# A change to a kernel

A Trainium2 kernel in raw Bass. Each change is traced through the code before it is run; then its result is given, and at the end why.

## The inputs

From the reference program:

~~~python
D_MODEL = 1024
BATCH = 1
SEQ = 1024
DEPTH = 2
DEC_BATCH = 1
DEC_SEQ = 32
PAST_LEN = 512
CHUNK = 64
QBLOCK = 128
N_A = DEPTH // 2
N_B = DEPTH - N_A
H_A = 8
DK_A = D_MODEL // (2 * H_A)
DV_A = D_MODEL // H_A
QK_A = H_A * DK_A
V_A = H_A * DV_A
IN_A = 2 * QK_A + 2 * V_A + 2 * H_A
H_B = 8
HD_B = D_MODEL // (2 * H_B)
K_B = H_B * 2 * HD_B
V_B = H_B * 2 * HD_B
Q_B = H_B * 2 * HD_B
D_FF = 4 * D_MODEL
EPS = 1e-6
NEG_INF = -1e30
kernel_name = 'yoco_mlstm_diffattn_stream_step'
_drawn_inputs = setup_inputs
def setup_inputs(seed: int = 0) -> dict:
    key = jax.random.key(seed)
    ks = jax.random.split(key, 32)
    def nrm(k, shape, scale):
        return jax.random.normal(k, shape, jnp.float32) * scale
    return {
        'x_prompt': nrm(ks[0], (BATCH, SEQ, D_MODEL), 1.0),
        'x_sample': nrm(ks[1], (DEC_BATCH, DEC_SEQ, D_MODEL), 1.0),
        'cache_k': nrm(ks[2], (DEC_BATCH, PAST_LEN, H_B, 2, HD_B), 1.0),
        'cache_v': nrm(ks[3], (DEC_BATCH, PAST_LEN, H_B, 2 * HD_B), 1.0),
        'state_c': nrm(ks[4], (N_A, DEC_BATCH, H_A, DK_A, DV_A), 0.5),
        'state_n': nrm(ks[5], (N_A, DEC_BATCH, H_A, DK_A), 0.5),
        'state_m': nrm(ks[6], (N_A, DEC_BATCH, H_A), 1.0),
        'w_in_a': nrm(ks[7], (N_A, D_MODEL, IN_A), D_MODEL ** -0.5),
        'b_i_a': nrm(ks[8], (N_A, H_A), 0.1),
        'b_f_a': 3.0 + nrm(ks[9], (N_A, H_A), 0.5),
        'g_h_a': 1.0 + nrm(ks[10], (N_A, V_A), 0.02),
        'w_out_a': nrm(ks[11], (N_A, V_A, D_MODEL), V_A ** -0.5),
        'g_kv': 1.0 + nrm(ks[12], (D_MODEL,), 0.02),
        'w_kv': nrm(ks[13], (D_MODEL, K_B + V_B), D_MODEL ** -0.5),
        'w_q_b': nrm(ks[14], (N_B, D_MODEL, Q_B), D_MODEL ** -0.5),
        'lambda_q1': nrm(ks[15], (N_B, HD_B), 0.1),
        'lambda_k1': nrm(ks[16], (N_B, HD_B), 0.1),
        'lambda_q2': nrm(ks[17], (N_B, HD_B), 0.1),
        'lambda_k2': nrm(ks[18], (N_B, HD_B), 0.1),
        'g_sub_b': 1.0 + nrm(ks[19], (N_B, V_B), 0.02),
        'w_o_b': nrm(ks[20], (N_B, V_B, D_MODEL), V_B ** -0.5),
        'g_mix_pre': 1.0 + nrm(ks[21], (DEPTH, D_MODEL), 0.02),
        'g_mix_post': 1.0 + nrm(ks[22], (DEPTH, D_MODEL), 0.02),
        'g_ffn_pre': 1.0 + nrm(ks[23], (DEPTH, D_MODEL), 0.02),
        'g_ffn_post': 1.0 + nrm(ks[24], (DEPTH, D_MODEL), 0.02),
        'w_up': nrm(ks[25], (DEPTH, D_MODEL, D_FF), D_MODEL ** -0.5),
        'w_down': nrm(ks[26], (DEPTH, D_FF, D_MODEL), D_FF ** -0.5),
    }
def setup_inputs(seed=0):
    import zlib
    import numpy as np
    out = dict(_drawn_inputs(seed))
    spreads = {}
    factors = {'g_h_a': 3.607,
     'g_kv': 2.857,
     'lambda_k2': 3.9,
     'g_sub_b': 5.544,
     'g_mix_post': 2.903,
     'g_ffn_pre': 3.21,
     'g_ffn_post': 3.373}
    for name, (base, spread) in spreads.items():
        noise = np.random.default_rng([zlib.crc32(name.encode()), seed]).standard_normal(out[name].shape)
        drawn = base * np.exp(spread * noise) if base else spread * noise
        out[name] = __import__('jax').numpy.asarray(drawn.astype(out[name].dtype))
    for name, factor in factors.items():
        out[name] = (out[name] * factor).astype(out[name].dtype)
    return out
~~~

## The kernel

This version passes the check below. Parts that the changes do not touch are left out, as marked.

~~~python
from contextlib import ExitStack
import math
import concourse.bass as bass
from concourse import mybir
F32 = mybir.dt.float32
F32R = mybir.dt.float32r
ALU = mybir.AluOpType
ACT = mybir.ActivationFunctionType
AX = mybir.AxisListType.X
P = 128
D = 1024
KB = D // P
SEQ, DEC = 1024, 32
T = SEQ + DEC
NG = 3
G = T // NG
# ... lines 17 to 21 left out
NCH = NT + 1
# ... lines 23 to 46 left out
RING = 6
# ... lines 48 to 50 left out
def stream_step(nc, x_prompt, x_sample, cache_k, cache_v, state_c, state_n, state_m, w_in, b_i, b_f, g_h, w_out,
# ... lines 52 to 54 left out
    with ExitStack() as ctx:
# ... lines 56 to 58 left out
        def sem(name):
            if name not in sems:
                sems[name] = ctx.enter_context(nc.semaphore(name))
            return sems[name]
        X = sb("X", [P, KB, T])
        XH = sb("XH", [P, KB, T], F32R)
        XL = sb("XL", [P, KB, T], F32R)
        WR = sb("WR", [P, 2, D])
        WH = sb("WH", [P, 2, D], F32R)
        WL = sb("WL", [P, 2, D], F32R)
        RB = sb("RB", [P, T])
        STG = sb("STG", [P, 2, T])
        SQ = sb("SQ", [P, T])
# ... lines 72 to 76 left out
        half = sb("half", [P, NCH])
# ... lines 78 to 98 left out
        Y = sb("Y", [P, KB, T])
        rows = Y
        XG = Y[:, :, :].rearrange("p k t -> p (k t)")[:, 0:2 * D].rearrange("p (j b t) -> p j b t", j=2, b=KB)
        with ExitStack() as sc:
            with ExitStack() as under:
                OUTB = sb("OUTB", [P, 4, D], F32, under)
            HH = sb("HH", [P, 4, T], F32R, sc)
            HL = sb("HL", [P, 4, T], F32R, sc)
            with ExitStack() as under:
                OUTA = sb("OUTA", [P, 3, D], F32, under)
            MT = sb("MT", [P, 2, G], F32, sc)
            M2 = sb("M2", [P, 2, G], F32, sc)
        with ExitStack() as sc:
# ... lines 112 to 117 left out
            XT = sb("XT", [P, 4, D], F32, sc)
# ... lines 119 to 131 left out
            mask = sb("mask", [P, LC], F32, sc)
        SN = SQ[:, 0:H * DV].rearrange("p (h e) -> p h e", h=H)
        with ExitStack() as sc:
            OG = sb("OG", [P, 4, T], F32, sc)
        PS = ctx.enter_context(nc.psum_tensor("PS", [P, 8, 512], F32))
        def gcol(name, k):
            j = GAINS.index(name) * KB
# ... lines 139 to 152 stand in the diff
        block = ctx.enter_context(nc.Block())
        w_in2, w_out2 = w_in[0], w_out[0]
        def weight_cols(w, c):
            return w[:, bass.ds(c * P, P)].rearrange("(k p) n -> p k n", p=P)
        def barrier(e, n):
            e.drain().then_inc(sem("phase"), 1)
            e.wait_ge(sem("phase"), 4 * n)
        PHASES = ["load"]
        WEIGHTS_AT = 5
        class Chunk:
            def __init__(self, i, m):
                self.n, self.par, self.half = 2 * i + m, m % 2, i + m // 2
                self.sample = isinstance(i, int) and self.n == NT
                self.L = DEC if self.sample else LC
                self.f = slice(0, self.L)
                self.cols = slice(SEQ, T) if self.sample else bass.ds(self.n * LC, LC)
# ... lines 169 to 176 left out
        class Tile:
            def __init__(self, q, m):
# ... lines 179 to 188 left out
                self.f = slice(0, self.L)
# ... lines 190 to 213 left out
                return P1[self.f, self.par, 0:self.keys]
        FILL = (2, 3, 4, 5, 6, 7)
        TAKE = (4, 6, 8)
        OUT_ROUND = (6, 7, 8)
        ATT_SET = 8
        PH = {n: i + 1 for i, n in enumerate(PHASES)}
# ... lines 220 to 225 stand in the diff
        def pieces(g):
            return [(3 * g + p, g * G + p * P, min(P, G - p * P)) for p in range(3)]
        class Items:
            def __init__(self, name):
                self.b, self.mlp = BOUNDS[name], name in MLP_BOUND
                if self.mlp:
# ... lines 232 to 235 left out
                self.first = 0 if self.mlp else 12
                self.per = 8 if self.mlp else 4
# ... lines 238 to 244 left out
            def steps(self, i):
                i -= self.first
                js = [i - 11] if self.mlp else [2 * i - 10, 2 * i - 9]
# ... lines 248 to 250 left out
            def at(self, n):
                return self.first + (n if self.mlp else n // 2)
        @block.sync
        def _(sp):
# ... lines 255 to 263 left out
            for s in range(2):
                sp.dma_start(WR[:, s, :].rearrange("p (k n) -> p k n", k=KB),
                             weight_cols(w_in2, s)).then_inc(sem(f"w_in{s}"), 16)
# ... lines 267 to 276 left out
            def load(w, s, src, k=KB):
                sp.wait_ge(sem("w_lo"), w - 1)
                sp.dma_start(WR[:, s, :].rearrange("p (k n) -> p k n", k=k), src).then_inc(sem(f"w_in{s}"), 16)
# ... lines 280 to 309 left out
        def _(pe):
            mm_done, bank_free, w_lo = sem("mm_done"), sem("bank_free"), sem("w_lo")
            def three(out, lh, ll, rh, rl, start, stop):
                pe.matmul(out, lh, rh, start=start, stop=False)
                pe.matmul(out, lh, rl, start=False, stop=False)
                return pe.matmul(out, ll, rh, start=False, stop=stop)
            def unit(s, w_count, g0, behind=None):
                pe.wait_ge(w_lo, w_count)
                for g in range(NG):
                    bank = PS[:, 3 * s + g, 0:G]
                    pe.wait_ge(bank_free, g0 + (g + 1))
                    for k in range(KB):
                        ws = slice(k * P, k * P + P)
                        mm = three(bank, WH[:, s, ws], WL[:, s, ws], XH[:, k, grp(g)], XL[:, k, grp(g)],
                                   k == 0, k == KB - 1)
                    mm.then_inc(mm_done, 1)
                    if behind is not None:
                        behind(g)
# ... lines 328 to 331 left out
            def first_pair(u0, g0, split, n=2, behind=None):
                pe.wait_ge(w_lo, u0 + n)
                pe.wait_ge(bank_free, g0 + RING)
                for k in range(KB):
                    pe.wait_ge(sem("x_lo"), KB * SPLITS[split] + k + 1)
                    ws = slice(k * P, k * P + P)
                    for s in range(n):
                        for g in range(NG):
                            mm = three(PS[:, 3 * s + g, 0:G], WH[:, s, ws], WL[:, s, ws], XH[:, k, grp(g)],
                                       XL[:, k, grp(g)], k == 0, k == KB - 1)
                            if k == KB - 1:
                                mm.then_inc(mm_done, 1)
# ... lines 344 to 404 left out
            for g in range(NG):
                pe.wait_ge(sem("x_lo0"), -(-(g + 1) * G // P))
# ... lines 407 to 416 left out
            def turn_in(C):
                pe.wait_ge(sem(f"ch_in{C.par}"), 16 * C.half + 16)
# ... lines 419 to 472 left out
            def fill(C, g):
                s = (C.par + 1) % 2
                pe.wait_ge(w_lo, C.n + (FILL0 + 1))
                pe.wait_ge(bank_free, 3 * C.n + (RING + 3 * FILL0 + g))
                for k in range(KB):
                    ws = slice(k * P, k * P + P)
                    mm = three(PS[:, 7, 0:G], WH[:, s, ws], WL[:, s, ws], XH[:, k, grp(g)], XL[:, k, grp(g)],
                               k == 0, k == KB - 1)
                mm.then_inc(mm_done, 1)
# ... lines 482 to 494 left out
            pe.wait_ge(bank_free, RING + 3 * FILL0)
# ... lines 496 to 506 left out
            def out_last(name, u0, g0):
                for u in (2, 3):
                    unit(u % 2, u0 + u + 1, g0 + 3 * u)
                for g in range(NG):
                    for u in range(4, KB):
                        t = 4 * g + u - 4
                        if g == 0:
                            pe.wait_ge(w_lo, u0 + u + 1)
                        pe.wait_ge(bank_free, g0 + 12 + t + 1)
                        for k in range(KB):
# ... lines 517 to 523 stand in the diff
                        mm.then_inc(mm_done, 1)
                        along(name, 4 * t + 4)
# ... lines 526 to 543 stand in the diff
                                spread(name, "y2")
                            if (g, s, k) == (1, 0, 5):
                                x_sums(name, 1)
                            if (g, s, k) == (1, 1, 2):
                                spread(name, "x1")
                        mm.then_inc(mm_done, 1)
                def last_stat(g):
                    if g == 0:
                        x_sums(name, 2)
                    if g == 1:
                        spread(name, "x2")
                if name == "b1":
# ... lines 556 to 562 stand in the diff
                        unit(m % 2, 8 * j + (u0 + m + 1), 36 * j + (g0 + 3 * m))
                    for d in range(4):
                        s = d % 2
                        pe.wait_ge(w_lo, 8 * j + (u0 + 5 + d))
                        for b in range(2):
                            for g in range(NG):
# ... lines 569 to 575 stand in the diff
                                               HH[:, k, grp(g)], HL[:, k, grp(g)], k == 0, k == 3)
                                mm.then_inc(mm_done, 1)
                group(0, True)
                with pe.Fori(1, FFG - 1) as j:
                    group(j)
                j, name = FFG - 1, ("b1", "b3")[l]
                for m in range(4):
                    unit(m % 2, 8 * j + (u0 + m + 1), 36 * j + (g0 + 3 * m))
                for g in range(NG):
                    for d in range(4):
                        for b in range(2):
                            i = 8 * g + 2 * d + b
                            if g == 0 and b == 0:
                                pe.wait_ge(w_lo, 8 * j + (u0 + 5 + d))
                            pe.wait_ge(bank_free, 36 * j + (g0 + 12 + i + 1))
                            for k in range(4):
                                if d == 0 and b == 0:
                                    pe.wait_ge(sem("h_lo"), 12 * j + (96 * l + 3 * k + g + 1))
                                if d < 2:
                                    ws = slice(k * 256 + b * P, k * 256 + b * P + P)
                                    wh, wl = WH[:, d, ws], WL[:, d, ws]
                                else:
                                    wh, wl = (w[:, k, b * P:b * P + P] for w in spare(d - 2, True))
                                mm = three(PS[:, i % 6, 0:G], wh, wl, HH[:, k, grp(g)], HL[:, k, grp(g)], k == 0, k == 3)
                            mm.then_inc(mm_done, 1)
                            along(name, 2 * i + 2)
            boundary("b0", U_MLP0, G_MLP0)
            mlp(0, U_MLP0, G_MLP0)
            boundary("b1", U_KV, G_KV)
            def rows_of(s, v3, first=False):
                pe.wait_ge(bank_free, RING + G_KV + 3 + v3 if first is False else RING + G_KV + 5)
# ... lines 607 to 613 left out
                pe.transpose(PS[0:DEC, 6, 0:P], STG[:, s, SEQ:T], ident[:, :]).then_inc(sem("kv_turned"), 1)
# ... lines 615 to 621 left out
            def att_scores(t, first):
# ... lines 623 to 625 left out
                if t.i == 0:
                    pe.wait_ge(bank_free, 3 * t.h + (RING + G_Q + 3))
# ... lines 628 to 678 left out
            def att_fill(q, t):
# ... lines 680 to 683 left out
                if i0 == 0:
                    pe.wait_ge(sem("kc_in"), t.h + 1)
                    pe.wait_ge(w_lo, 2 * q + (U_Q + t.hp + 2))
                if i0 % 24 == 0:
                    pe.wait_ge(bank_free, 6 * q + (RING + unit0 + g))
                for k in range((i0 % 24) // 3, (i0 % 24) // 3 + 4):
                    ws = slice(k * P, k * P + P)
                    mm = three(PS[:, 7, 0:G], WH[:, s, ws], WL[:, s, ws], XH[:, k, grp(g)], XL[:, k, grp(g)],
                               k == 0, k == KB - 1)
                if i0 % 24 == 12:
                    mm.then_inc(mm_done, 1)
            def att_cache(q, t):
                pe.wait_ge(sem("ck_in"), 32 * q + (16 * t.hp + 16))
                pe.wait_ge(bank_free, 6 * q + (RING + G_Q + 3 * (t.hp + 1)))
# ... lines 698 to 727 left out
            out_last("b2", U_WO, G_WO)
            boundary("b2", U_MLP1, G_MLP1)
            mlp(1, U_MLP1, G_MLP1)
            def out_rows(t):
                L = P if t < NT else DEC
                pe.wait_ge(sem("x_new"), 72 + 8 * (-(-(t * P + L) // G)))
                if t < 3:
                    pe.wait_ge(bank_free, RING + G_MLP1 + 36 * FFG)
# ... lines 736 to 750 left out
        @block.scalar
        def _(act):
            mm_done, bank_free, w_hi = sem("mm_done"), sem("bank_free"), sem("w_hi")
            def split_hi(s, u2, g):
                act.wait_ge(sem(f"w_in{s}"), 16 * u2 + 16)
                if g is not None:
# ... lines 757 to 765 stand in the diff
                    act.activation(RB[:, c], PS[:, 6 + b % 2, 0:c.stop - c.start], ACT.Copy).then_inc(sem("rb"), 1)
            def take_rms(name, what):
                act.wait_ge(sem("tok_spread"), stat(name, what) + 1)
# ... lines 769 to 779 stand in the diff
                act.activation(XH[:, k, grp(g)], X[:, k, grp(g)], ACT.Copy, scale=gcol(pre, k)).then_inc(sem("bx_hi"), 1)
                if k >= 3:
                    act.wait_ge(sem("xq_add"), 21 * b + 7 * g + k - 2)
                act.activation(SQ[:, grp(g)] if k == 0 else STG[:, k % 2, grp(g)], X[:, k, grp(g)], ACT.Square)\
                    .then_inc(sem("squared_x"), 1)
            def last_pass(name, pre, freed, u0, done):
                it = Items(name)
                for i in range(it.first, 24):
                    square(it, i, freed)
                    for n, what in ((10, "y0"), (18, "y1"), (22, "x0")):
                        if i == it.at(n) and (pre or what != "x0"):
                            take_rms(name, what)
                    for j in it.steps(i) if pre else ():
                        x_step(name, j, pre)
                    if pre and i == it.at(18):
                        split_hi(0, u0 // 2, done[0])
                    if pre and i == it.at(20):
                        split_hi(1, u0 // 2, done[1])
# ... lines 798 to 803 stand in the diff
            act.sem_inc(sem("x_cp_a"), 2)
            barrier(act, PH["load"])
            act.wait_ge(sem("gains_turned"), 1)
            act.activation(GN[:, :], PS[:, 7, 0:88], ACT.Copy).then_inc(sem("gains"), 1)
            def weights_hi():
                split_hi(0, 0, None)
                act.wait_ge(sem("wg_in"), 16)
                act.wait_ge(sem("wg_zero"), 2)
                act.activation(WGH[:, :, 0:8], WG[:, :, 0:8], ACT.Copy).then_inc(sem("wg_hi"), 1)
                act.activation(WGH[:, :, 32:40], WG[:, :, 8:16], ACT.Copy).then_inc(sem("wg_hi"), 1)
            def tile(t):
                return (slice(t * P, t * P + P), P) if t < NT else (slice(SEQ, T), DEC)
            def x_tile(t):
# ... lines 817 to 820 left out
                act.activation(SQ[0:L, 0:D], XT[0:L, t % 4, :], ACT.Square, accum_out=TV[0:L, 0, t:t + 1])\
                    .then_inc(sem("x_sumsq"), 1)
                act.wait_ge(sem("x_turned"), t + 1)
                act.activation(X[:, 0:4, c], PS[:, 2 * (t % 2), 0:4 * L].rearrange("p (b t) -> p b t", b=4), ACT.Copy)\
                    .then_inc(sem("x_cp_a"), 1)
            def x_hi(t):
                c, L = tile(t)
                act.wait_ge(sem("x_scaled"), t + 1)
                act.activation(XH[:, :, c], XG[:, t % 2, :, 0:L], ACT.Copy).then_inc(sem("x_hi0"), 1)
# ... lines 830 to 839 left out
            def stored_unit(i, s, n3, dst, sigmoid=False):
                act.wait_ge(bank_free, n3 + (RING + 3))
                if sigmoid:
                    act.activation(STG[:, s, :], STG[:, s, :], ACT.Sigmoid).then_inc(sem("o_sig"), 1)
# ... lines 844 to 895 left out
            def chunk_in(C):
                act.wait_ge(sem("c_turned"), C.n + 1)
                act.activation(KN[C.f, :], PS[C.f, 6, :], ACT.Copy, scale=K_SCALE).then_inc(sem("c_kn"), 1)
# ... lines 899 to 905 left out
            def chunk_out(C):
                act.wait_ge(sem("c_num"), C.n + 1)
                act.wait_ge(sem("c_hT"), C.n + 1)
                for a in range(2):
                    act.activation(HN[C.f, a:6:2, :], PS[C.f, a, 0:3 * (DV + 1)].rearrange("p (h e) -> p h e", h=3)[:, :, 0:DV],
                                   ACT.Copy).then_inc(sem("c_hn"), 1)
                for a in range(2):
                    act.activation(HN[C.f, 6 + a, :], PS[C.f, 2 + 3 * a, 0:DV], ACT.Copy).then_inc(sem("c_hn"), 1)
# ... lines 914 to 916 left out
                for a in range(2):
                    act.activation(C.number(2)[:, 6 + a:7 + a], PS[C.f, 2 + 3 * a, DV:DV + 1], ACT.Copy).then_inc(sem("c_qn"), 1)
                act.wait_ge(sem("c_hn"), 4 * C.n + 8)
                act.activation(SN[C.f, :, :], HN[C.f, :, :], ACT.Square).then_inc(sem("c_sn"), 1)
# ... lines 921 to 961 left out
            for k in range(KB):
                act.wait_ge(sem("h_gated"), k + 1)
                act.activation(XH[:, k, :], Y[:, k, :], ACT.Copy).then_inc(sem("x_hi"), 1)
# ... lines 965 to 968 left out
            def out_dense(name, g0, u0, pre, u1, g1):
                it = Items(name)
                for u in range(4):
                    if u:
                        split_hi((u + 1) % 2, (u0 + u + 1) // 2, g0 + 3 * u)
                    for g in range(NG):
                        square(it, 3 * u + g, RING + g0)
                split_hi(1, (u0 + 5) // 2, g0 + 12)
                for e in range(2):
                    split_spare(e, (u0 + 6) // 2, g0 + 12, False)
                last_pass(name, pre, RING + g0, u1, (g0 + 21, g0 + 22))
            act.wait_ge(sem("st_out"), 128)
            act.wait_ge(sem("m_st"), 32)
            out_dense("b0", G_OUT, U_OUT, "ffn_pre0", U_MLP0, G_MLP0)
            def mlp(l, u0, g0):
                def half(j, n, m, g):
                    act.wait_ge(bank_free, RING + 36 * j + (g0 + n + 1))
# ... lines 986 to 999 stand in the diff
                            half(j, 3 * m + g, m, g)
                def group(j, first=False):
                    up(j, first)
                    for d in range(4):
                        split_hi((d + 1) % 2, 4 * j + (u0 // 2 + (d + 5) // 2), 36 * j + (g0 + 12 + 6 * d))
                group(0, first=True)
# ... lines 1006 to 1009 left out
                split_hi(1, 4 * j + u0 // 2 + 2, g1)
                for e in range(2):
                    split_spare(e, 4 * j + u0 // 2 + 3, g1, True)
                last_pass(("b1", "b3")[l], ("kv", None)[l], RING + g1, (U_KV, None)[l], (g1 + 18, g1 + 20))
            mlp(0, U_MLP0, G_MLP0)
# ... lines 1015 to 1018 left out
            def kv_unit(i, s, h, dp, ds_, keys, behind_split=None, first=False):
                act.wait_ge(bank_free, RING + G_KV + 5 + s if first else RING + 6 * i + (G_KV + 3 * s + 3))
                if keys:
                    store(s, kT_s[h], STG[:, s, :], "kt_st")
                if not first:
                    split_hi(s, i + (U_KV // 2 + 1), 6 * i + (G_KV + 3 * s + 3))
# ... lines 1025 to 1027 left out
                for b in range(2):
                    act.wait_ge(sem("kv_turned"), 6 * i + (3 * s + b + 1))
                    act.activation(OT[:, s, 4 * b:4 * b + 4, :], PS[:, 6 + b, :].rearrange("p (t c) -> p t c", t=4),
                                   ACT.Copy).then_inc(sem("kv_rows"), 1)
                act.wait_ge(sem("kv_turned"), 6 * i + (3 * s + 3))
                act.activation(OT[0:DEC, s, NT, :], PS[0:DEC, 6, 0:P], ACT.Copy).then_inc(sem("kv_rows"), 1)
# ... lines 1034 to 1047 left out
            def queries_in(blocks):
                for k in blocks:
                    act.activation(XH[:, k, :], X[:, k, :], ACT.Copy, scale=gcol("mix_pre1", k)).then_inc(sem("x_hi"), 1)
# ... lines 1051 to 1069 left out
            def att_extras(q, t, first, last):
                h, more = t.h, not (last and t.hp == 1)
                if t.i == 0:
                    act.wait_ge(sem("a_ckT"), h + 1)
                    act.activation(KK[:, t.hp, SEQ:SCOL], PS[:, 7, :], ACT.Copy).then_inc(sem("kc_in"), 1)
# ... lines 1075 to 1084 left out
                if not more:
# ... lines 1086 to 1090 left out
                    if t.i < H - 2:
# ... lines 1092 to 1095 left out
                        act.dma_start(STG[:, k % 2, :], o_s[k]).then_inc(sem(f"o_in{k % 2}"), 16)
            def att_square(h, hp):
                act.wait_ge(sem("a_oc"), 9 * h + 9)
                act.wait_ge(sem("a_ss"), h)
                act.activation(SQS[:, :, :], OC[:, hp, :, :], ACT.Square).then_inc(sem("a_sq"), 1)
# ... lines 1101 to 1108 left out
            def att_out(h, r, dst):
                act.wait_ge(sem("a_oT"), 3 * h + (r + 1))
                c = slice(512 * r, min(512 * r + 512, T))
                act.activation(dst[:, c], PS[:, 6, 0:c.stop - c.start], ACT.Copy).then_inc(sem("a_otc"), 1)
# ... lines 1113 to 1145 left out
            act.activation(XH[:, KB - 2, :], OTS, ACT.Copy, scale=gcol("sub", KB - 2)).then_inc(sem("x_hi"), 1)
# ... lines 1147 to 1151 left out
            act.activation(XH[:, KB - 1, :], OTL, ACT.Copy, scale=gcol("sub", KB - 1)).then_inc(sem("x_hi"), 1)
            out_dense("b2", G_WO, U_WO, "ffn_pre1", U_MLP1, G_MLP1)
            mlp(1, U_MLP1, G_MLP1)
            def out_rows(t):
                act.wait_ge(sem("y_turned"), t + 1)
                for b in range(2 if t < 5 else 1):
                    act.activation(y_half(t, b), PS[0:P if t < NT else DEC, 2 * (t % 3) + b, :], ACT.Copy)\
# ... lines 1159 to 1164 left out
        @block.vector
        def _(dve):
            mm_done, bank_free, w_hi, w_lo = sem("mm_done"), sem("bank_free"), sem("w_hi"), sem("w_lo")
            def split_lo(s, u1):
                dve.wait_ge(w_hi, u1)
                dve.tensor_tensor(WL[:, s, :], WR[:, s, :], WH[:, s, :].bitcast(F32), ALU.subtract).then_inc(w_lo, 1)
# ... lines 1171 to 1177 stand in the diff
                dve.tensor_scalar(TV[:, 1, 3 * g:3 * g + 2], PS[:, 7, 3 * g:3 * g + 2], EPS, None, ALU.add)
                dve.tensor_scalar(TV[0:G - 2 * P, 1, 3 * g + 2:3 * g + 3], PS[0:G - 2 * P, 7, 3 * g + 2:3 * g + 3], EPS, None,
                                  ALU.add).then_inc(sem("tok_var"), 1)
            def rms_ready(name, what):
                dve.wait_ge(sem("rb"), 3 + stat(name, what) + 1)
            def step_lo(name, j, pre):
                g, k = j // KB, j % KB
                dve.wait_ge(sem("bx_hi"), 24 * BOUNDS[name] + j + 1)
                dve.scalar_tensor_tensor(XL[:, k, grp(g)], X[:, k, grp(g)], gcol(pre, k), XH[:, k, grp(g)].bitcast(F32),
                                         ALU.mult, ALU.subtract).then_inc(sem("bx_lo"), 1)
            def x_step(name, j, post, pre):
# ... lines 1189 to 1195 stand in the diff
                if pre and j:
                    step_lo(name, j - 1, pre)
            def add_square(it, i):
                o, g = it.order[i]
                if o:
                    dve.wait_ge(sem("squared"), 24 * it.b + i + 1)
                    dve.wait_ge(sem("yq_add"), it.adds(i) - 1)
                    dve.tensor_tensor(SQ[:, grp(g)], SQ[:, grp(g)], STG[:, o % 2, grp(g)], ALU.add)\
                        .then_inc(sem("yq_add"), 1)
            def add_x(it, j):
                g, k = j // KB, j % KB
                if k:
                    dve.wait_ge(sem("squared_x"), 24 * it.b + j + 1)
                    dve.wait_ge(sem("xq_add"), 21 * it.b + 7 * g + k - 1)
                    dve.tensor_tensor(SQ[:, grp(g)], SQ[:, grp(g)], STG[:, k % 2, grp(g)], ALU.add)\
                        .then_inc(sem("xq_add"), 1)
            def last_pass(name, post, pre, done, u0):
                it = Items(name)
                if not it.mlp:
# ... lines 1215 to 1226 stand in the diff
                        if i == it.at(n) and (pre or what != "x0"):
                            token_var(name, what)
                    for j in it.steps(i):
                        x_step(name, j, post, pre)
                        if pre and j:
                            add_x(it, j - 1)
                    if pre and i == it.at(19 if it.mlp else 20):
                        split_lo(0, u0 + 1)
                    if pre and i == it.at(21):
# ... lines 1236 to 1241 stand in the diff
                    if j == 14:
                        token_var(name, "y2")
                    if pre and j == 20:
                        token_var(name, "x1")
                if pre:
                    step_lo(name, 23, pre)
                    add_x(it, 23)
            def x_lo(k, gain, name):
                dve.wait_ge(sem("x_hi"), KB * SPLITS[name] + k + 1)
                if gain is None:
                    dve.tensor_tensor(XL[:, k, :], Y[:, k, :], XH[:, k, :].bitcast(F32), ALU.subtract)\
                        .then_inc(sem("x_lo"), 1)
                    return
                src = X[:, k, :] if name != "wo" else STG[:, k % 2, :] if k < KB - 2 else OTS if k < KB - 1 else OTL
                dve.scalar_tensor_tensor(XL[:, k, :], src, gcol(gain, k), XH[:, k, :].bitcast(F32),
                                         ALU.mult, ALU.subtract).then_inc(sem("x_lo"), 1)
            dve.memset(TV[:, :, :], 1.0)
            dve.memset(half[:, :], -0.5)
            dve.memset(mean_eps[:, 0:1], 1.0 / P)
            dve.memset(mean_eps[:, 1:2], EPS)
            dve.memset(ones[:, :], 1.0 / D)
            dve.sem_inc(bank_free, RING)
# ... lines 1264 to 1266 left out
            dve.tensor_scalar(GN[:, 80:88], GN[:, 80:88], 1.0 - LAM_INIT, None, ALU.mult)
            def weights_lo():
                split_lo(0, 1)
                dve.wait_ge(sem("wg_zero"), 2)
                dve.wait_ge(sem("wg_hi"), 2)
                dve.tensor_tensor(WGL[:, :, 0:8], WG[:, :, 0:8], WGH[:, :, 0:8].bitcast(F32), ALU.subtract)
                dve.tensor_tensor(WGL[:, :, 32:40], WG[:, :, 8:16], WGH[:, :, 32:40].bitcast(F32), ALU.subtract)\
                    .then_inc(sem("wg_lo"), 1)
            def x_tile(t):
# ... lines 1276 to 1282 left out
                dve.tensor_tensor(XG[:, t % 2, :, 0:L], X[:, :, c], GN[:, g0:g0 + KB].unsqueeze(2).to_broadcast([P, KB, L]),
                                  ALU.mult).then_inc(sem("x_scaled"), 1)
# ... lines 1285 to 1297 left out
            dve.tensor_scalar(TV[:, 1, :], TV[:, 0, :], 1.0 / D, EPS, ALU.mult, ALU.add).then_inc(sem("n0_var"), 1)
# ... lines 1299 to 1316 left out
            def take(s, g, n):
                dve.wait_ge(mm_done, n)
                dve.tensor_tensor(STG[:, s, grp(g)], PS[:, 3 * s + g, 0:G], RB[:, grp(g)], ALU.mult)\
                    .then_inc(bank_free, 1)
# ... lines 1321 to 1340 left out
            dve.tensor_scalar(tmp, tmp, 1.0, None, ALU.add).then_inc(sem("g_one"), 1)
# ... lines 1342 to 1348 left out
            dve.tensor_tensor_scan(rows[0:H, R_M, SEQ:T], rows[0:H, R_LF, SEQ:T], rows[0:H, R_LI, SEQ:T], bg[:, 2:3],
                                   ALU.add, ALU.max).then_inc(sem("g_m"), 1)
# ... lines 1351 to 1369 left out
            def masked(C):
                dve.wait_ge(sem("dt_in"), 16 * C.n + 16)
                dve.wait_ge(sem("sel"), 2)
                dve.tensor_tensor(DT[C.f, :, C.f], DT[C.f, :, C.f], mask[C.f, C.f].unsqueeze(1).to_broadcast([C.L, H, C.L]),
                                  ALU.add).then_inc(sem("c_masked"), 1)
            def inter(C):
                dve.wait_ge(sem("qi_in"), 32 * C.n + 32)
                dve.wait_ge(sem(f"ch_in{C.par}"), 16 * C.half + 16)
                dve.tensor_copy(DEC4[:, :], QI[:, :, C.L - 1]).then_inc(sem("c_dec"), 1)
                dve.wait_ge(sem("c_dec"), C.n + 1)
                dve.tensor_tensor(QI[:, :, C.f], CH[:, C.par, 0:4, C.f], QI[:, :, C.f], ALU.mult).then_inc(sem("c_qi"), 1)
# ... lines 1381 to 1386 left out
            def weighted(C):
                dve.wait_ge(sem("c_scores"), C.n + 1)
                dve.wait_ge(sem("c_dt"), 8 * C.n + 8)
                for a in range(2):
                    dve.scalar_tensor_tensor(SD[C.f, a:H:2, C.f], PS[C.f, 3 + a, 0:4 * C.L].rearrange("p (h t) -> p h t", h=4),
                                             K_SCALE, DT[C.f, a:H:2, C.f], ALU.mult, ALU.mult).then_inc(sem("c_sd"), 1)
# ... lines 1393 to 1417 left out
            def normed(C):
                dve.wait_ge(sem("c_pow"), C.n + 1)
                cl(C, 8, dve.tensor_tensor(C.number(7), C.number(6), C.number(3), ALU.mult))
                dve.tensor_tensor(HN[C.f, :, :], HN[C.f, :, :], C.number(7).unsqueeze(2).to_broadcast([C.L, H, DV]),
                                  ALU.mult).then_inc(sem("c_hs"), 1)
# ... lines 1423 to 1426 left out
            def take_o(C, g):
                s = (C.par + 1) % 2
                if g == 0:
                    dve.wait_ge(sem(f"stg{s}"), 16 * C.half + 16 * (8 + C.par))
                dve.wait_ge(mm_done, 3 * C.n + (3 * FILL0 + g + 1))
                dve.tensor_tensor(STG[:, s, grp(g)], PS[:, 7, 0:G], RB[:, grp(g)], ALU.mult).then_inc(bank_free, 1)
            def step(C, N, filled):
# ... lines 1434 to 1446 left out
                if filled:
                    take_o(C, 2)
                    split_lo((C.par + 1) % 2, C.n + (FILL0 + 3))
# ... lines 1450 to 1465 left out
            for k in range(KB):
# ... lines 1467 to 1469 left out
                dve.scalar_tensor_tensor(Y[:, k, :], Y[:, k, :], gcol("h", k), OG[:, k % 4, :], ALU.mult, ALU.mult)\
                    .then_inc(sem("h_gated"), 1)
                if k:
                    x_lo(k - 1, None, "h")
            x_lo(KB - 1, None, "h")
            def out_dense(name, u0, g0, post, pre, u1):
                it = Items(name)
                for u in range(4):
# ... lines 1478 to 1485 stand in the diff
                for e in range(2):
                    split_spare(e, u0 + 7 + e, False)
                last_pass(name, post, pre, g0, u1)
# ... lines 1489 to 1495 stand in the diff
                    dve.wait_ge(sem("h_sq"), 12 * j + (96 * l + n + 1))
                    dve.tensor_tensor(HL[:, m, grp(g)], M2[:, n % 2, :], HH[:, m, grp(g)].bitcast(F32), ALU.subtract)\
                        .then_inc(sem("h_lo"), 1)
                def up(j, first=False):
                    name = ("b0", "b2")[l]
                    for n in range(12):
# ... lines 1502 to 1517 stand in the diff
                def group(j, first=False):
                    up(j, first)
                    for d in range(4):
                        split_lo((d + 1) % 2, 8 * j + (u0 + d + 6))
                        for b in range(2):
                            for g in range(NG):
                                n = 12 + 6 * d + 3 * b + g
                                dve.wait_ge(mm_done, 36 * j + (g0 + n + 1))
                                y = Y[:, 2 * d + b, grp(g)]
                                if first:
                                    dve.tensor_copy(y, PS[:, 3 * b + g, 0:G]).then_inc(bank_free, 1)
                                else:
                                    dve.tensor_tensor(y, y, PS[:, 3 * b + g, 0:G], ALU.add).then_inc(bank_free, 1)
# ... lines 1531 to 1535 left out
                split_lo(1, 8 * j + (u0 + 6))
                for e in range(2):
                    split_spare(e, 8 * j + (u0 + 7 + e), True)
                last_pass(("b1", "b3")[l], ("ffn_post0", "ffn_post1")[l], ("kv", None)[l], 36 * j + g0 + 12, (U_KV, None)[l])
            mlp(0, U_MLP0, G_MLP0)
            for n in range(6):
                s, g = n % 2, n // 2
                if n == 4:
                    split_lo(1, U_KV + 4)
                    token_var("b1", "x2")
                if s == 0:
                    rms_ready("b1", f"x{g}")
                dve.wait_ge(mm_done, G_KV + n + 1)
                dve.tensor_tensor(STG[:, s, grp(g)], PS[:, n, 0:G], RB[:, grp(g)], ALU.mult).then_inc(bank_free, 1)
# ... lines 1550 to 1568 left out
            def take_q(g, n, s, bank):
                dve.wait_ge(mm_done, n)
                dve.scalar_tensor_tensor(QQ[:, s, grp(g)], PS[:, bank, 0:G], ATT_SCALE, RB[:, grp(g)],
                                         ALU.mult, ALU.mult).then_inc(bank_free, 1)
# ... lines 1573 to 1606 left out
            def att_norm(h, hp):
                dve.wait_ge(sem("a_pow"), h + 1)
                dve.tensor_tensor(OC[:, hp, :, :], OC[:, hp, :, :], HS[:, 3, :].unsqueeze(2).to_broadcast([P, NCH, P]),
                                  ALU.mult).then_inc(sem("a_on"), 1)
# ... lines 1611 to 1646 left out
        def _(pool):
            def token_pow(name, what):
                n, g = stat(name, what), int(what[1])
                c = slice(3 * g, 3 * g + 3)
                pool.wait_ge(sem("tok_var"), n + 1)
                pool.tensor_tensor(TV[:, 2, c], TV[:, 1, c], half[:, 0:3], ALU.pow).then_inc(sem("tok_pow"), 1)
# ... lines 1653 to 1663 left out
            pool.tensor_tensor(TV[:, 2, :], TV[:, 1, :], half[:, :], ALU.pow).then_inc(sem("n0_pow"), 1)
# ... lines 1665 to 1669 left out
            def chunk_pow(C):
                pool.wait_ge(sem("c_den"), 8 * C.n + 7)
                pool.tensor_tensor(C.number(6), C.number(5), half[C.f, 0:H], ALU.pow).then_inc(sem("c_pow"), 1)
            with pool.Fori(0, NT // 2) as i:
                for m in range(2):
                    chunk_pow(Chunk(i, m))
            chunk_pow(Chunk(NT // 2, 0))
            def boundary(name, pre=True):
                for what in ("y0", "y1", "x0", "y2", "x1", "x2") if pre else ("y0", "y1", "y2"):
                    if what != "x2" or name == "b1":
                        token_pow(name, what)
# ... lines 1681 to 1687 stand in the diff
                            .then_inc(sem("h_sq"), 1)
                group(0, True)
                with pool.Fori(1, FFG) as j:
                    group(j)
            boundary("b0")
            mlp(0, G_MLP0)
            boundary("b1")
# ... lines 1695 to 1704 left out
            def att_pow(h):
                pool.wait_ge(sem("a_var"), h + 1)
                pool.tensor_tensor(HS[:, 3, :], HS[:, 2, :], half[:, :], ALU.pow).then_inc(sem("a_pow"), 1)
# ... lines 1708 to 1716 left out
            boundary("b2")
            mlp(1, G_MLP1)
# ... lines 1719 to 1743 left out
~~~

## The check

Each version is built for the chip and then run in the instruction-level simulator with its race detector on. The run must end, and the outputs must be finite and agree with the reference within bounds. A version can fail by a data race, a semaphore race, a deadlock, NaN or inf, wrong values, a read of memory that it has not written, or a refusal by the build. The simulator fills memory that was never written with NaN and refuses most reads of bytes that still belong to an earlier tile.

## Change 1, to the kernel above

~~~diff
--- before.py
+++ after.py
@@ -139,14 +139,16 @@
             return GN[:, j + k:j + k + 1] if isinstance(k, int) else GN[:, bass.ds(k + j, 1)]
         def grp(g):
             return slice(g * G, (g + 1) * G)
-        HLF = HL[:, :, :].rearrange("p k t -> p (k t)")
         def spare(e, mlp):
             if mlp:
                 c = slice(2 * G, 2 * G + 256)
                 return XH[:, 4 * e:4 * e + 4, c], XL[:, 4 * e:4 * e + 4, c]
-            return tuple(HLF[:, (2 * a + e) * D:(2 * a + e + 1) * D].rearrange("p (k n) -> p k n", k=KB) for a in range(2))
-        def raw_in(e, mlp):
-            return WR[:, e, :].rearrange("p (k n) -> p k n", k=4 if mlp else KB)
+            c = slice(e * G, e * G + 256)
+            return HH[:, :, c], HL[:, :, c]
+        def raw_in(s):
+            return WR[:, s, :].rearrange("p (k n) -> p k n", k=4)
+        def spare_block(e, k):
+            return tuple(w[:, k // 2, (k % 2) * P:(k % 2) * P + P] for w in spare(e, False))
         def y_half(t, b):
             row = OUTA[:, t, :] if t < 3 else WR[:, t - 3, :] if t < 5 else OUTB[0:P if t < NT else DEC, t - 5, :]
             return row[:, 512 * b:512 * b + 512]
@@ -220,6 +222,7 @@
         SPLITS = {n: i for i, n in enumerate(["h", "n2", "wo"])}
         BOUNDS = {n: i for i, n in enumerate(["b0", "b1", "b2", "b3"])}
         MLP_BOUND = ("b1", "b3")
+        UNITS_AT = {"b0": 3, "b1": 2, "b2": 3}
         def stat(name, what):
             order = ("y0", "y1", "x0", "y2", "x1", "x2") if name != "b3" else ("y0", "y1", "y2")
             return 6 * BOUNDS[name] + order.index(what)
@@ -517,7 +520,7 @@
                             if u < 6:
                                 wh, wl = WH[:, u % 2, k * P:k * P + P], WL[:, u % 2, k * P:k * P + P]
                             else:
-                                wh, wl = (w[:, k, :] for w in spare(u - 6, False))
+                                wh, wl = spare_block(u - 6, k)
                             mm = three(PS[:, t % 6, 0:G], wh, wl, XH[:, k, grp(g)], XL[:, k, grp(g)], k == 0, k == KB - 1)
                             if k == 3:
                                 along(name, 4 * t + 2)
@@ -526,18 +529,19 @@
             first_pair(U_OUT, G_OUT, "h")
             out_last("b0", U_OUT, G_OUT)
             def boundary(name, u0, g0):
-                b = BOUNDS[name]
+                b, nu = BOUNDS[name], UNITS_AT[name]
                 for g in range(NG):
-                    for s in range(2):
+                    for s in range(nu):
                         if g == 0:
                             pe.wait_ge(w_lo, u0 + s + 1)
-                        pe.wait_ge(bank_free, g0 + 2 * g + s + 1)
+                        pe.wait_ge(bank_free, g0 + nu * g + s + 1)
                         for k in range(KB):
                             if s == 0:
                                 pe.wait_ge(sem("bx_lo"), 24 * b + 8 * g + k + 1)
                             ws = slice(k * P, k * P + P)
-                            mm = three(PS[:, 2 * g + s, 0:G], WH[:, s, ws], WL[:, s, ws], XH[:, k, grp(g)],
-                                       XL[:, k, grp(g)], k == 0, k == KB - 1)
+                            wh, wl = (WH[:, s, ws], WL[:, s, ws]) if s < 2 else spare_block(s, k)
+                            mm = three(PS[:, (nu * g + s) % 6, 0:G], wh, wl, XH[:, k, grp(g)], XL[:, k, grp(g)],
+                                       k == 0, k == KB - 1)
                             if (g, s, k) == (0, 0, 5):
                                 y_sums(name, 2)
                             if (g, s, k) == (0, 1, 1):
@@ -556,7 +560,7 @@
                     last_stat(0)
                     last_stat(1)
                 else:
-                    unit(0, u0 + 3, g0 + 6, last_stat)
+                    unit(1, u0 + 4, g0 + 9, last_stat)
             def mlp(l, u0, g0):
                 def group(j, first=False):
                     for m in range(3 if first else 0, 4):
@@ -569,7 +573,7 @@
                                 pe.wait_ge(bank_free, 36 * j + (g0 + 12 + 6 * d + 3 * b + g + 1))
                                 for k in range(4):
                                     if d == 0 and b == 0:
-                                        n = 2 * g + k if first and k < 2 else 3 * k + g
+                                        n = 3 * g + k if first and k < 3 else 3 * k + g
                                         pe.wait_ge(sem("h_lo"), 12 * j + (96 * l + n + 1))
                                     ws = slice(k * 256 + b * P, k * 256 + b * P + P)
                                     mm = three(PS[:, 3 * b + g, 0:G], WH[:, s, ws], WL[:, s, ws],
@@ -757,9 +761,9 @@
                     act.wait_ge(mm_done, g)
                 act.activation(WH[:, s, :], WR[:, s, :], ACT.Copy).then_inc(w_hi, 1)
             def split_spare(e, u2, g, mlp):
-                act.wait_ge(sem(f"w_in{e}"), 16 * u2 + 16)
+                act.wait_ge(sem(f"w_in{e % 2}"), 16 * u2 + 16)
                 act.wait_ge(mm_done, g)
-                act.activation(spare(e, mlp)[0], raw_in(e, mlp), ACT.Copy).then_inc(w_hi, 1)
+                act.activation(spare(e, mlp)[0], raw_in(e % 2), ACT.Copy).then_inc(w_hi, 1)
             def take_first():
                 for b, c in enumerate((slice(0, 512), slice(512, SEQ), slice(SEQ, T))):
                     act.wait_ge(sem("n0_spread"), b + 1)
@@ -769,11 +773,17 @@
                 act.activation(RB[:, grp(int(what[1]))], PS[:, 6, 0:G], ACT.Copy).then_inc(sem("rb"), 1)
             def square(it, i, freed):
                 o, g = it.order[i]
-                act.wait_ge(bank_free, freed + i + 1)
+                ps = PS[:, i % 6, 0:G]
+                if it.mlp:
+                    act.wait_ge(bank_free, freed + i + 1)
+                else:
+                    act.wait_ge(mm_done, freed - RING + i + 1)
                 if it.reuse(i) is not None:
                     act.wait_ge(sem("yq_add"), it.reuse(i))
-                act.activation(SQ[:, grp(g)] if o == 0 else STG[:, o % 2, grp(g)], Y[:, o, grp(g)], ACT.Square)\
-                    .then_inc(sem("squared"), 1)
+                act.activation(SQ[:, grp(g)] if o == 0 else STG[:, o % 2, grp(g)], Y[:, o, grp(g)] if it.mlp else ps,
+                               ACT.Square).then_inc(sem("squared"), 1)
+                if not it.mlp:
+                    act.activation(Y[:, o, grp(g)], ps, ACT.Copy).then_inc(bank_free, 1)
             def x_step(name, j, pre):
                 b, g, k = BOUNDS[name], j // KB, j % KB
                 act.wait_ge(sem("x_new"), 24 * b + j + 1)
@@ -798,6 +808,8 @@
                 for j in it.rest() if pre else ():
                     if j == 16:
                         take_rms(name, "y2")
+                    if j == 15 and not it.mlp:
+                        split_spare(2, u0 // 2 + 1, 0, False)
                     x_step(name, j, pre)
                     if j == 20:
                         take_rms(name, "x1")
@@ -986,14 +998,12 @@
                     act.activation(HH[:, m, grp(g)], MT[:, n % 2, :], ACT.Square).then_inc(sem("h_hi"), 1)
                 def up(j, first=False):
                     if first:
-                        split_hi(0, u0 // 2 + 1, g0 + 5)
-                        for n in range(6):
-                            if n == 2:
-                                split_hi(1, u0 // 2 + 1, g0 + 6)
-                            if n == 4:
+                        for n in range(9):
+                            if n == 6:
+                                split_hi(1, u0 // 2 + 1, g0 + 8)
                                 take_rms(("b0", "b2")[l], "x2")
-                            half(j, n, n % 2, n // 2)
-                    for m in range(2 if first else 0, 4):
+                            half(j, n, n % 3, n // 3)
+                    for m in range(3 if first else 0, 4):
                         if not (first and m < 3):
                             split_hi((m + 1) % 2, 4 * j + (u0 // 2 + (m + 1) // 2), 36 * j + (g0 + 3 * m))
                         for g in range(NG):
@@ -1171,7 +1181,7 @@
             def split_spare(e, u1, mlp):
                 dve.wait_ge(w_hi, u1)
                 hi, lo = spare(e, mlp)
-                dve.tensor_tensor(lo, raw_in(e, mlp), hi.bitcast(F32), ALU.subtract).then_inc(w_lo, 1)
+                dve.tensor_tensor(lo, raw_in(e % 2), hi.bitcast(F32), ALU.subtract).then_inc(w_lo, 1)
             def token_var(name, what):
                 n, g = stat(name, what), int(what[1])
                 dve.wait_ge(sem("tok_sum"), n + 1)
@@ -1189,7 +1199,8 @@
                 g, k, n = j // KB, j % KB, 24 * BOUNDS[name] + j + 1
                 if k == 0:
                     rms_ready(name, f"y{g}")
-                dve.tensor_tensor(Y[:, k, grp(g)], Y[:, k, grp(g)], RB[:, grp(g)], ALU.mult).then_inc(sem("y_scaled"), 1)
+                for b in range(0 if k == 0 else k + 1, min(k + 2, KB)):
+                    dve.tensor_tensor(Y[:, b, grp(g)], Y[:, b, grp(g)], RB[:, grp(g)], ALU.mult).then_inc(sem("y_scaled"), 1)
                 dve.wait_ge(sem("y_scaled"), n)
                 dve.scalar_tensor_tensor(X[:, k, grp(g)], Y[:, k, grp(g)], gcol(post, k), X[:, k, grp(g)], ALU.mult, ALU.add)\
                     .then_inc(sem("x_new"), 1)
@@ -1215,12 +1226,10 @@
                     add_square(it, it.first - 1)
                 for i in range(it.first, 24):
                     o, g = it.order[i]
-                    dve.wait_ge(mm_done, done + i + 1)
-                    y, ps = Y[:, o, grp(g)], PS[:, (i - it.first) % 6, 0:G]
                     if it.mlp:
-                        dve.tensor_tensor(y, y, ps, ALU.add).then_inc(bank_free, 1)
-                    else:
-                        dve.tensor_copy(y, ps).then_inc(bank_free, 1)
+                        dve.wait_ge(mm_done, done + i + 1)
+                        y = Y[:, o, grp(g)]
+                        dve.tensor_tensor(y, y, PS[:, i % 6, 0:G], ALU.add).then_inc(bank_free, 1)
                     if i > it.first:
                         add_square(it, i - 1)
                     for n, what in ((9, "y0"), (17, "y1"), (21, "x0")):
@@ -1236,6 +1245,8 @@
                         split_lo(1, u0 + 2)
                 add_square(it, 23)
                 for j in it.rest():
+                    if pre and j == 16 and not it.mlp:
+                        split_spare(2, u0 + 3, False)
                     x_step(name, j, post, pre)
                     if pre:
                         add_x(it, j - 1)
@@ -1478,8 +1489,6 @@
                     if u:
                         split_lo((u + 1) % 2, u0 + u + 2)
                     for g in range(NG):
-                        dve.wait_ge(mm_done, g0 + 3 * u + g + 1)
-                        dve.tensor_copy(Y[:, u, grp(g)], PS[:, 3 * (u % 2) + g, 0:G]).then_inc(bank_free, 1)
                         if u or g:
                             add_square(it, 3 * u + g - 1)
                 split_lo(1, u0 + 6)
@@ -1489,7 +1498,7 @@
             out_dense("b0", U_OUT, G_OUT, "mix_post0", "ffn_pre0", U_MLP0)
             def mlp(l, u0, g0):
                 def spot(n, first):
-                    return (n % 2, n // 2, n) if first and n < 6 else (n // 3, n % 3, n % 6)
+                    return (n % 3, n // 3, n % 6) if first and n < 9 else (n // 3, n % 3, n % 6)
                 def low(j, n, first=False):
                     m, g, _ = spot(n, first)
                     dve.wait_ge(sem("h_hi"), 12 * j + (96 * l + n + 1))
@@ -1502,16 +1511,14 @@
                         m, g, bank = spot(n, first)
                         if n % 3 == 0 and not (first and n < 9):
                             split_lo((m + 1) % 2, 8 * j + (u0 + m + 2))
-                        if first and n == 4:
+                        if first and n == 6:
                             split_lo(1, u0 + 4)
                             token_var(name, "x2")
-                        if first and n < 6 and m == 0:
+                        if first and n < 9 and m == 0:
                             rms_ready(name, f"x{g}")
                         dve.wait_ge(mm_done, 36 * j + (g0 + n + 1))
                         dve.scalar_tensor_tensor(MT[:, n % 2, :], PS[:, bank, 0:G], 0.0, RB[:, grp(g)], ALU.max, ALU.mult)\
                             .then_inc(bank_free, 1)
-                        if first and n == 0:
-                            split_lo(0, u0 + 3)
                         if n:
                             low(j, n - 1, first)
                     low(j, 11, first)
@@ -1681,7 +1688,7 @@
             def mlp(l, g0):
                 def group(j, first=False):
                     for n in range(12):
-                        if first and n == 4:
+                        if first and n == 6:
                             token_pow(("b0", "b2")[l], "x2")
                         pool.wait_ge(sem("bank_free"), RING + 36 * j + (g0 + n + 1))
                         pool.tensor_tensor(M2[:, n % 2, :], MT[:, n % 2, :], MT[:, n % 2, :], ALU.mult)\
~~~

### Trace

1. The hunks, in order.
- `spare(e, False)` moves from flat HL slices to `HH[:, :, e*G:e*G+256]` and the same columns of HL. `raw_in` loses a parameter, and `spare_block` is new.
- `UNITS_AT` gives b0 and b2 three boundary units, b1 two.
- `out_last` reads its spares through `spare_block`.
- PE `boundary` loops over `nu` units, with bank `(nu*g+s)%6`. Its closing unit becomes `unit(1, u0 + 4, g0 + 9, last_stat)`.
- PE `group` gets a new `h_lo` index for `k < 3`.
- ACT `split_spare` uses slot `e % 2`. `square` reads PSUM and copies to Y, incrementing `bank_free`, for the dense bounds. `split_spare(2, ...)` is added at j=15, and `up(first)` is rewritten for nine items.
- DVE `split_spare` changes its source slot. `x_step` scales one block ahead. The dense PSUM copies go, and `split_spare(2)` is added at j=16. `spot` and `up` are rewritten for nine items.
- Pool moves `token_pow` x2 from n=4 to n=6.

2. Spare layout. The raw slot holds block k at element 128k. Viewed as 4 by 256, that is row `k // 2`, column `(k % 2) * P`, which is what `spare_block` returns. With G=352, e=0,1,2 cover columns 0:256, 352:608 and 704:960 of 1056, so they are in bounds and disjoint. HH and HL are F32R, as WH and WL are. Consistent.

3. Does writing HH at b0 destroy OG, which shares its region? ACT writes it after `mm_done` reaches g0+12. Those matmuls needed `x_lo`, which DVE issues after the OG reads that increment `h_gated`. ACT itself also waited on `h_gated`. Closed.

4. ACT takes the dense outputs. `freed - RING + i + 1` is g0+i+1, the count DVE used to wait for. Bank i%6 agrees with `first_pair` (items 0..5), with `unit` (item 3u+g), and with `PS[:, t % 6]` (item 12+t, since 12 is a multiple of 6). `bank_free` sits on the Copy, behind the Square of the same bank on one strict FIFO, so all 24 releases are present. `first_pair` waits `g0 + RING`, so earlier increments are in before ACT's first one.

5. Does DVE read Y before ACT's Copy lands, given that `squared` rises before the Copy? `x_step` at k=0 calls `rms_ready(name, f"y{g}")`. The matching `take_rms` follows the copies in ACT order: y0 at i=17 covers items up to 15, y1 at i=21 covers items up to 19, and y2 comes after all 24. The Trainium skill gives ScalarE a strict FIFO, and the `rb` increment fires on completion. Closed. DVE's first MLP take also comes after y2, so its `bank_free` increments do not mix with ACT's.

6. `x_step` scaling: k=0 scales blocks 0 and 1, k=1 scales 2, k=6 scales 7, and k=7 scales none. That is eight per group, and before each read at least k+1 have been issued and waited for. Closed.

7. Spare 2. ACT at j=15 waits for the slot 0 load of unit u0+2 and raises `w_hi` to u0+3. DVE at j=16 waits for u0+3 and raises `w_lo`. PE at s=2 waits `w_lo` u0+3. DVE reaches j=16 without needing ACT past j=15. No cycle.

8. Is spare 2 overwritten while PE still reads it? Item 8 (g=2, s=2) reads HH columns 704:960, and ACT's `half` for n=6 writes `HH[:, 0, 704:1056]`. `split_hi(1, u0 // 2 + 1, g0 + 8)` covers only items 0..7. Then `take_rms(..., "x2")` waits for the spread that PE issues in `last_stat(1)`, after item 10. The Trainium skill says matmuls start and complete in program order, so item 8 is done. DVE's HL write follows `h_hi`. Closed.

9. Boundary units for b0, with n = 3g+s. Items 0..8 cover m=0,1,2 for g=0,1,2 in banks 0..5,0..2. The wait `g0 + nu * g + s + 1` is g0+n+1, the release of the item six earlier. The closing `unit(1, u0 + 4, g0 + 9, last_stat)` is m=3: WH slot 1 holding unit u0+3, banks 3,4,5, items 9,10,11. After it `mm_done` is g0+12, and all four m are finished.

10. What does `group(0, True)` then issue? The unchanged line is `for m in range(3 if first else 0, 4):` with body `unit(m % 2, 8 * j + (u0 + m + 1), 36 * j + (g0 + 3 * m))`. With first true and j=0, m takes the value 3, giving `unit(1, u0 + 4, g0 + 9)`. That is the same unit again. Before the change the boundary stopped at m=2 (`unit(0, u0 + 3, g0 + 6, last_stat)`), so starting at 3 was right. Now the boundary has done m=3 and the start did not move. Could some other line skip it? Both the range and its body are printed, and neither tests for it.

11. Following the duplicate. For g=0 it waits `w_lo` u0+4 and `bank_free` g0+10, both already met by the first copy. It then restarts accumulation in `PS[:, 3, 0:G]` with start at k=0. DVE's take of n=9 reads bank 3 after `mm_done` g0+10, which the first copy supplied. To be safe the rewrite would need item 9's release, `bank_free` RING+g0+10 = g0+16, and the wait is six lower. So PE's write of bank 3 and DVE's read of it are unordered; banks 4 and 5 are the same for items 10 and 11. The Trainium skill calls a TensorE write and a VectorE read of one bank and quadrant together a collision.

12. The counts also slip. The duplicate raises `mm_done` to g0+15 with no new product. DVE's take of n=12 waits `36 * j + (g0 + n + 1)` = g0+13, met by the duplicate's first increment, so it may read bank 0 before the down projection has written it. All later `mm_done` waits run at least three early, which could also give wrong values. Nothing here needs an increment that never comes, so a hang is not indicated.

13. Remaining places. `spot` (n%3, n//3) matches PE's order. The `h_lo` index 3g+k for k<3 matches n, and m=3 uses 9+g. `split_lo(1, u0 + 4)` precedes DVE's `token_var` x2, so PE's first m=3 unit can start, and Pool's x2 power at n=6 has its earlier items. For b1, nu=2 leaves the old banks and waits.

14. Weighing. Only the duplicated m=3 unit fails, and it is met in the first MLP. Its earliest effect is the bank 3 to 5 rewrite against DVE's unguarded reads, ahead of the early `mm_done` takes, which are themselves unordered accesses. Wrong values would follow if the run went on. The forecast is a data race in PSUM.

Verdict before the run: it fails with a data race (chance of passing: 4 in 100).

### Result

The version failed with a data race.

~~~text
PsumBankConflict: PSUM bank conflict (core 0): DVE READ(PS) and the earlier PE WRITE(PS) both use PSUM bank 3, partitions 0-31, and nothing orders them: the earlier instruction is PE instruction #3286 and engine DVE is only synchronized with PE instructions through #3244.
Prior Instruction I-2680 :  PE Matmult out=[dt.float32@PS_set+1536:[[4096, 128], [1, 352]]] in=[dt.float32r@XH_set+5280:[[8448, 128], [1, 352]], dt.float32r@WL_set+1664:[[2048, 128], [1, 128]]] start_tensor_calc=False stop_tensor_calc=False tile_size=(128, 128) tile_position=(0, 0) 
Current Instruction I-13406 : DVE TensorScalarPtr wait:S[mm_done]>=106 out=[dt.float32@MT_set+352:[[704, 128], [1, 352]]] in=[dt.float32@PS_set+1536:[[4096, 128], [1, 352]], 0, dt.float32@RB_set:[[1056, 128], [1, 352]]] op0=AluOpType.max reverse0=False op1=AluOpType.mult reverse1=False apply_transpose=False is_tensor_scalar_addr=False is_scalar_tensor_tensor=True is_tensor_tensor_scan=False negate_second_output=False  update:S[bank_free]++1
~~~

## Trying a fix

Step 10 found the duplicated m=3 unit and step 11 its effect on bank 3. PE #3286 is that second copy's matmul for k=5, g=0 in slot 1; DVE's `mm_done` >= 106 is the take of n=9, synchronized only through #3244. The cure is to start `group` past m=3.

~~~diff
--- before.py
+++ after.py
@@ -564,5 +564,5 @@
             def mlp(l, u0, g0):
                 def group(j, first=False):
-                    for m in range(3 if first else 0, 4):
+                    for m in range(4 if first else 0, 4):
                         unit(m % 2, 8 * j + (u0 + m + 1), 36 * j + (g0 + 3 * m))
                     for d in range(4):
~~~

With `first` true the range is empty, so the boundary's items 0 to 11 are the only up products and `mm_done` stands at g0+12 before the down projection. DVE's take n=12 then waits for the real item 12, and banks 3 to 5 are rewritten only after their releases. Both MLPs share this line. The remaining risk is a hidden fault in the spare layout, ACT's dense copies or the left-out sync loads; the recounted waits and slots agree. Chance of passing: 85 in 100.

The patched version passed the check.

The pass confirms that the second m=3 unit was the fault: the first group's loop is now empty and nothing else changed. The patch cures it, adds no wait, and gives up no overlap and no part of the change. Both MLPs go through the mended line, so no other place needs it. The run does not test the hunks of the change one by one, and the patched version was not run on a chip.

## Why change 1 failed

The deciding rule is in the code's counts: a PSUM bank may be written again only once its last item's release has been waited for, and each increment of `mm_done` must stand for the item that its waiter counts. Before the change the start of 3 was right, because `boundary` stopped at `unit(0, u0 + 3, g0 + 6, last_stat)`, which is m=2.

A chip could be harmed, if the write and the read fall together in time: the Trainium skill's PSUM page says such an overlap raises PSUM_COLLISION and mostly gives the reader wrong data (not run).

The trace in hindsight. Steps 10 and 11 decided the case, and they hold: the first asked what `group(0, True)` issues after the enlarged boundary, the second compared the wait with the missing release. Step 12's early `mm_done` counts follow from the code, but no run shows them; the patched version lacks them, since the duplicate is gone. The pass also supports, in the simulator only, the closings on spare columns, ACT's release and the one-ahead scaling. Step 3 took the overlap of HH with OG from an allocator that is left out.

To carry over. When a change moves a unit of work from a loop into the stage before it, recheck the loop's start: an untouched bound can issue that unit twice, rewriting PSUM banks and advancing the completion count early.
